# A change to a kernel

A Trainium2 kernel in raw Bass. Each change is traced through the code before it is run; then its result is given, and at the end why.

## The inputs

From the reference program:

~~~python
D_MODEL = 1024
BATCH = 1
SEQ = 1024
DEPTH = 1
MIX_WIDTH = D_MODEL
CONV_CH = MIX_WIDTH // 2
CONV_GROUPS = 8
CONV_WIDTH = 31
RWKV_HEAD = 64
RWKV_CH = MIX_WIDTH - CONV_CH
RWKV_HEADS = RWKV_CH // RWKV_HEAD
LORA_W = 32
LORA_A = 32
LORA_V = 32
LORA_G = 96
RWKV_IN = 3 * RWKV_CH + LORA_W + LORA_A + LORA_G
IN_COLS = 2 * CONV_CH + RWKV_IN
N_GROUPS = 4
EXPERTS_PER_GROUP = 8
N_EXPERTS = N_GROUPS * EXPERTS_PER_GROUP
TOP_K = 2
EXPERT_FF = 512
MOE_BLOCK = 512
PLE_DIM = 256
NORM_EPS = 1e-6
LN_EPS = 1e-5
GN_EPS = 64e-5
kernel_name = "hymba_conformer_rwkv7_hmoe"
~~~

The reference program's inputs, by name, type and shape:

~~~text
x: float32 [1, 1024, 1024]
p: float32 [1, 1, 1024, 256]
mix_norm: float32 [1, 1024]
w_in: float32 [1, 1024, 2720]
conv_w: float32 [1, 31, 512]
conv_b: float32 [1, 512]
conv_ln_g: float32 [1, 512]
conv_ln_b: float32 [1, 512]
rwkv_mu: float32 [1, 1696]
rwkv_w0: float32 [1, 512]
rwkv_w2: float32 [1, 32, 512]
rwkv_a0: float32 [1, 512]
rwkv_a2: float32 [1, 32, 512]
rwkv_g2: float32 [1, 96, 512]
rwkv_kk: float32 [1, 512]
rwkv_ka: float32 [1, 512]
rwkv_rk: float32 [1, 8, 64]
rwkv_gn_g: float32 [1, 512]
rwkv_gn_b: float32 [1, 512]
rwkv_v0: float32 [0, 512]
rwkv_v1: float32 [0, 512, 32]
rwkv_v2: float32 [0, 32, 512]
w_out: float32 [1, 1024, 1024]
ffn_norm: float32 [1, 1024]
router_group_w: float32 [1, 1024, 4]
router_group_b: float32 [1, 4]
router_expert_w: float32 [1, 4, 1024, 8]
router_expert_b: float32 [1, 4, 8]
expert_w_gate: float32 [1, 32, 1024, 512]
expert_w_up: float32 [1, 32, 1024, 512]
expert_w_down: float32 [1, 32, 512, 1024]
ple_norm: float32 [1, 1024]
ple_gate_w: float32 [1, 1024, 1024]
ple_proj_w: float32 [1, 256, 1024]
final_norm: float32 [1024]
~~~

## The kernel

This version passes the check below. Parts that the changes do not touch are left out, as marked.

~~~python
from contextlib import ExitStack
import numpy as np
import concourse.bass as bass
from concourse import mybir
F32 = mybir.dt.float32
BF16 = mybir.dt.bfloat16
I32 = mybir.dt.int32
U32 = mybir.dt.uint32
ALU = mybir.AluOpType
ACT = mybir.ActivationFunctionType
AX_X = mybir.AxisListType.X
P = 128
T = 1024
# ... lines 14 to 17 left out
PAIRS = 4
HD = 64
C = 64
NCH = T // C
TAPS = 31
G = 4
# ... lines 24 to 33 left out
LEVELS = (2, 4, 8, 16, 32)
# ... lines 35 to 77 left out
class Chain:
    def __init__(self, eng, sem):
        self.eng, self.sem, self.base, self.n = eng, sem, 0, 0
    def link(self, ins):
        self.n += 1
        ins.then_inc(self.sem, 1)
        self.eng.wait_ge(self.sem, self.base + self.n)
    def enter(self, i, per):
        self.outer, self.per = self.base + self.n, per
        self.base, self.n = self.outer + i * per, 0
    def leave(self, count):
        assert self.n == self.per, (self.n, self.per)
        self.base, self.n = self.outer + count * self.per, 0
def program(nc, t):
    with ExitStack() as ctx:
        def sb(name, shape, dt=F32, where=ctx):
            return where.enter_context(nc.sbuf_tensor(name, shape, dt))
        def sem(name):
            return ctx.enter_context(nc.semaphore(name))
        ps = ctx.enter_context(nc.psum_tensor("ps", [P, 8, HALF], F32))
# ... lines 98 to 108 left out
        reset = sb("reset", [P, T], BF16)
# ... lines 110 to 113 left out
        PCH = sb("PCH", [P, NCH, PAIRS])
        def V(name, i=0, n=1, rows=P):
            return vec[0:rows, VCOL[name] + i:VCOL[name] + i + n]
        def VD(name, i):
            return vec[:, bass.ds(i + VCOL[name], 1)]
        def flat(x):
            return x[:, :, :].rearrange("p a c -> p (a c)")
        def flat2(x):
            return x.rearrange("p a b c -> p (a b c)")
        def twice(x):
            return x.unsqueeze(2).to_broadcast([P, PAIRS, 2, C])
        def over_pairs(m):
            return m.unsqueeze(1).to_broadcast([P, PAIRS, C])
        def over_pairs2(m):
            return m.rearrange("p (a c) -> p a c", a=2).unsqueeze(1).to_broadcast([P, PAIRS, 2, C])
        def K(name, n=None, rows=P):
            w = dict(_ccols)[name]
            return cst[0:rows, CCOL[name]:CCOL[name] + (n or w)]
        arena = sb("arena", [P, ARENA * 256])
        class Region:
            def __init__(self, kib):
                self.at = int(kib * 256)
            def take(self, *shape, rows=P):
                n = int(np.prod(shape))
                x = arena[0:rows, self.at:self.at + n]
                self.at += n
                assert self.at <= ARENA * 256
                if len(shape) == 1:
                    return x
                names = "abcde"[:len(shape)]
                return x.rearrange(f"p ({' '.join(names)}) -> p {' '.join(names)}",
                                   **{q: w for q, w in zip(names[1:], shape[1:])})
        m = Region(0)
        pk = m.take(NCH, PAIRS, 5, C)
        m = Region(80)
        uT = m.take(KT, T)
        wz = [m.take(KT * P) for s in range(3)]
        wa2 = m.take(P, rows=2 * 32)
        zr, zk, zv = (m.take(T + 1) for _ in range(3))
        zval = m.take(T)
        b_ld = m.take(T)
        b_e1 = m.take(T)
        b_c = m.take(T)
        b_a = m.take(T)
        b_rs = m.take(T)
        b_ks = m.take(T)
        b_t = m.take(T)
        b_kk = m.take(T)
        b_sq = m.take(T)
        lora_nrm = m.take(T)
        lora = lora_nrm[0:64, :]
        nrm = lora_nrm[64:66, :]
        wl = lora
        glu = m.take(TAPS - 1 + T)
# ... lines 168 to 187 stand in the diff
        squares = [hb[q] for q in (0, 1, 3, 4)]
        Ybd = m.take(NCH, 2, C)
        g2s = m.take(P, rows=96)
        bonesrk = m.take(P)
        gst = m.take(4, NCH)
        m = Region(0)
# ... lines 194 to 200 left out
        m = Region(160)
# ... lines 202 to 207 left out
        O1, O2, Os, slotm, rank, tbase = (m.take(TT, E) for _ in range(6))
        og, gl1, gl2 = (m.take(TT, G) for _ in range(3))
        esel, e2nd, o1, o2, ew = (m.take(TT, EPG) for _ in range(5))
        gmax, gtop, gsum, gp, m1, m2, etop, dm = (m.take(TT) for _ in range(8))
        cnt, nb, incl, excl = (m.take(E) for _ in range(4))
        ovc = m.take(OVF, E)
        ov = m.take(OVF + 1)
        m = Region(32)
# ... lines 216 to 221 left out
        m = Region(96)
# ... lines 223 to 227 left out
        m = Region(64)
        plew = m.take(KT, D)
        m = Region(96)
        projw = m.take(PLE // P, D)
        yg = [[m.take(D) for k in range(2)] for b in range(2)]
        hs, ns, ob, oq, th2 = ([m.take(D) for b in range(2)] for _ in range(5))
# ... lines 234 to 250 left out
        s_bdz = sem("s_bdz")
        s_bdx = [sem(f"s_bdx{b}") for b in range(2)]
        s_gram = [sem(f"s_gram{b}") for b in range(2)]
        s_turn = [sem(f"s_turn{b}") for b in range(2)]
# ... lines 255 to 260 stand in the diff
        s_ti = [sem(f"s_ti{b}") for b in range(2)]
        s_tt = [sem(f"s_tt{b}") for b in range(2)]
        s_scan = sem("s_scan")
        s_ru = sem("s_ru")
        s_s = sem("s_s"); s_y = sem("s_y")
        s_ti0 = [sem(f"s_ti0{b}") for b in range(2)]
        s_zero = sem("s_zero"); s_zf = sem("s_zf"); s_ycl = sem("s_ycl"); s_wout = sem("s_wout"); s_g2 = sem("s_g2")
# ... lines 268 to 285 left out
        NL = len(LEVELS)
        block = ctx.enter_context(nc.Block())
        @block.sync
        def _(sp):
# ... lines 290 to 299 left out
            with sp.Fori(1, TT // 2) as i:
# ... lines 301 to 306 left out
            with sp.Fori(0, PAIRS - 1) as j:
# ... lines 308 to 318 left out
                sp.dma_start(t["yconv"][j], yc[:, :]).then_inc(s_ycst, 16)
            for s in range(2):
                sp.wait_ge(s_zmm[s], 2 * PAIRS)
                sp.dma_start(wz[s][:, :], t["w_conv"][2 * (PAIRS - 1) + s]).then_inc(s_w[s], 16)
# ... lines 323 to 330 stand in the diff
            with sp.Fori(E, NBLK) as n:
                sp.dma_start(t["ybuf"][bass.ds(n * BLK, BLK), :], zero[:, :]).then_inc(s_zf, 16)
# ... lines 333 to 338 stand in the diff
                sp.wait_ge(s_gmm, p)
                sp.dma_start(g2s[:, :], t["g2"][p]).then_inc(s_g2, 16)
            sp.wait_ge(s_go, PAIRS)
            for b in range(2):
# ... lines 343 to 346 left out
            with sp.Fori(1, TT // 2) as i:
# ... lines 348 to 355 left out
            def block_rows(b, n):
                sp.dma_start(xb[b][:, :], t["xbuf"][bass.ds(n * BLK, BLK), :]).then_inc(s_xb[b], 16)
# ... lines 358 to 366 left out
            with sp.Fori(0, E // 2 - 1) as i:
# ... lines 368 to 376 left out
            with sp.Fori(0, OVF) as n:
                with sp.If(novf > n):
                    e = sp.value_load(ctl[0:1, bass.ds(n, 1)], min_val=0, max_val=E - 1)
# ... lines 380 to 382 left out
                    sp.dma_start(wg[0][:, :, :], t["wg"][bass.ds(e, 1)].rearrange("o (k p) f -> p (o k) f", p=P))\
                        .then_inc(s_wg[0], 16)
                    sp.dma_start(wu[0][:, :, :], t["wu"][bass.ds(e, 1)].rearrange("o (k p) f -> p (o k) f", p=P))\
                        .then_inc(s_wu[0], 16)
                    sp.wait_ge(s_dn, n + E)
                    sp.dma_start(wd[0][:, :, :], t["wd"][bass.ds(e, 1)].rearrange("o (k p) d -> p (o k) d", p=P))\
# ... lines 389 to 398 left out
            with sp.Fori(1, TT // 2) as i:
# ... lines 400 to 405 left out
        def _(pe):
            pe.sem_inc(s_zmm[2], 1)
            pe.wait_ge(s_const, 32)
            ident = K("ident")
            with pe.Fori(0, TT // 2) as i:
                for b in range(2):
                    pe.wait_ge(s_xn, 2 * i + b + 1)
                    pe.wait_ge(s_uT, 2 * i + b + 1)
                    for k in range(KT):
                        last = pe.transpose(ps[:, 2 * b + k // 4, (k % 4) * P:(k % 4 + 1) * P],
                                            xn[b][:, k * P:(k + 1) * P], ident)
# ... lines 417 to 430 left out
            with pe.Fori(0, PAIRS) as j:
# ... lines 432 to 448 left out
                for h in range(2):
                    last = pe.matmul(ps[64:66, 6 + h, :], K("sel2"), b_sq[:, h * HALF:(h + 1) * HALF],
# ... lines 451 to 459 left out
            pe.wait_ge(s_z[1], 2 * PAIRS + 1)
            pe.wait_ge(s_z[0], 2 * PAIRS + 1)
            def bank(b, q, w):
                return ps[:, 3 * b + q, 0:PAIRS * w].rearrange("p (a w) -> p a w", a=PAIRS)
# ... lines 464 to 503 stand in the diff
                        pe.wait_ge(s_ti[b], NL * i + lv + 1)
# ... lines 505 to 548 stand in the diff
            for h2 in range(2):
                for j in range(PAIRS):
                    last = pe.matmul(ps[:, 6 + h2, :], K("ones"), yconv[:, j, h2 * HALF:(h2 + 1) * HALF],
                                     start=(j == 0), stop=(j == PAIRS - 1))
            last.then_inc(s_lnm, 1)
            pe.wait_ge(s_lnc, PAIRS)
            for h2 in range(2):
                for j in range(PAIRS):
                    pe.wait_ge(s_lnsq, j + 1)
                    last = pe.matmul(ps[:, 6 + h2, :], K("ones"), squares[j][:, h2 * HALF:(h2 + 1) * HALF],
                                     start=(j == 0), stop=(j == PAIRS - 1))
            last.then_inc(s_lnq, 1)
            with pe.Fori(0, PAIRS) as p:
# ... lines 562 to 573 left out
                for n in range(NCH):
                    last = pe.matmul(ps[:, n // 8, (n % 8) * C:(n % 8 + 1) * C],
                                     Ybd[:, n, :, :].rearrange("p a c -> p (a c)"), K("istack"), start=True, stop=True)
# ... lines 577 to 581 left out
            with pe.Fori(0, TT // 2) as i:
# ... lines 583 to 591 left out
                for b in range(2):
# ... lines 593 to 595 left out
                    for k in range(KT):
                        last = pe.transpose(ps[:, 4 + k // 4, (k % 4) * P:(k % 4 + 1) * P], u2s[b][:, k * P:(k + 1) * P],
                                            ident)
# ... lines 599 to 605 left out
            pe.matmul(ps[:, 0, 0:TT * E], K("before"), flat(Os), start=True, stop=True)
            pe.matmul(ps[:, 1, 0:TT * E], K("ones"), flat(Os), start=True, stop=True).then_inc(s_cmm, 1)
            def turn_rows(n, b, q):
                pe.wait_ge(s_xb[b], 16 * q + 16)
                pe.wait_ge(s_xts, n + 1)
                for k in range(KT):
                    last = pe.transpose(ps[:, 4 + k // 4, (k % 4) * P:(k % 4 + 1) * P], xb[b][:, k * P:(k + 1) * P], ident)
# ... lines 613 to 664 left out
            def gate_tile(n, b, i):
# ... lines 666 to 672 left out
                for k in range(2):
                    last = pe.transpose(ps[:, 0, k * P:(k + 1) * P], pin[b][:, k * P:(k + 1) * P], ident)
# ... lines 675 to 687 left out
            with pe.Fori(0, TT // 2) as i:
# ... lines 689 to 691 left out
        def _(act):
            act.sem_inc(s_z[2], 1)
            act.sem_inc(s_y, 2)
# ... lines 695 to 697 left out
            with act.Fori(0, TT // 2) as i:
                mine.enter(i, 2)
                for b in range(2):
                    act.wait_ge(s_x[b], 16 * i + 16)
                    col = bass.ds(2 * i + b, 1)
                    mine.link(act.activation(b_e1[:, :], xin[b][:, 0:D], ACT.Square, accum_out=ssq[:, col]))
                    act.activation(std[:, col], ssq[:, col], ACT.Sqrt, scale=1.0 / D, bias=eps_rms[:, :]).then_inc(s_std, 1)
            mine.leave(TT // 2)
            def evac(s, n, out, func, rows=P, **kw):
                act.wait_ge(s_zmm[s], n + 1)
                act.activation(out, ps[0:rows, 2 * s:2 * s + 2, :].rearrange("p a c -> p (a c)"), func,
                               **kw).then_inc(s_z[s], 1)
            evac(0, 0, zr[0:64, 1:T + 1], ACT.Copy, 64)
            evac(1, 0, zk[0:96, 1:T + 1], ACT.Copy, 96)
# ... lines 712 to 716 left out
            with act.Fori(0, PAIRS) as j:
                act.wait_ge(s_dmm, j + 1)
                act.wait_ge(s_pair, j + 1)
                act.activation(b_ld[:, :], low, ACT.Tanh, scale=0.5, bias=w0h[:, bass.ds(j, 1)]).then_inc(s_dth, 1)
                evac(0, 2 * j + 1, zr[:, 1:T + 1], ACT.Copy)
                act.wait_ge(s_amm, j + 1)
                act.activation(b_a[:, :], low, ACT.Tanh, scale=0.5, bias=a0h[:, bass.ds(j, 1)]).then_inc(s_ath, 1)
                evac(1, 2 * j + 1, zk[:, 1:T + 1], ACT.Copy)
                evac(2, j + 1, zv[:, 1:T + 1], ACT.Copy)
# ... lines 726 to 731 left out
                act.activation(b_sq[:, :], b_kk[:, :], ACT.Square).then_inc(s_sq, 1)
                evac(0, 2 * j + 2, zval[:, :], ACT.Copy)
                act.wait_ge(s_ssmm, j + 1)
                act.activation(nrm[:, :], ps[64:66, 6:8, :].rearrange("p a c -> p (a c)"), ACT.Sqrt).then_inc(s_nrm, 1)
# ... lines 736 to 766 stand in the diff
            act.wait_ge(s_lnq, 1)
            act.activation(hb[2][:, :], low, ACT.Sqrt, scale=1.0 / 512, bias=eps_ln[:, :]).then_inc(s_lns, 1)
            lin, tnh = (hb[3], hb[0]), (hb[4], hb[1])
            for j in range(PAIRS):
# ... lines 771 to 773 left out
                act.activation(lin[j % 2][:, :], yconv[:, j, :], ACT.Identity, scale=lngh[:, j:j + 1],
# ... lines 775 to 777 left out
            with act.Fori(0, PAIRS) as p:
# ... lines 779 to 781 left out
                act.activation(gst[:, 2, :], gst[:, 1, :], ACT.Sqrt, scale=1.0 / HD, bias=eps_gn[:, :]).then_inc(s_gsd, 1)
# ... lines 783 to 785 left out
            with act.Fori(0, TT // 2) as i:
                mine.enter(i, 2)
                for b in range(2):
                    n = 2 * i + b
                    act.wait_ge(s_omm, n + 1)
                    tok = bass.ds(256 * i + P * b, P)
                    act.activation(yTs[b][:, 0:PAIRS, :], yconv[:, :, tok], ACT.Copy)
                    act.activation(yTs[b][:, PAIRS:KT, :], yT[:, :, tok], ACT.Copy).then_inc(s_yts, 1)
                for b in range(2):
                    n = 2 * i + b
                    act.wait_ge(s_h, n + 3)
                    mine.link(act.activation(osq[:, :], h[:, bass.ds(n, 1), :].rearrange("p o d -> p (o d)"), ACT.Square,
                                             accum_out=ssq2[:, bass.ds(n, 1)]))
                    act.activation(std2[:, bass.ds(n, 1)], ssq2[:, bass.ds(n, 1)], ACT.Sqrt, scale=1.0 / D,
                                   bias=eps_rms[:, :]).then_inc(s_sd2, 1)
                for b in range(2):
                    act.wait_ge(s_t2, 2 * i + b + 1)
                    act.activation(flat(u2T), ps[:, 4:6, :].rearrange("p a c -> p (a c)"), ACT.Copy).then_inc(s_u2T, 1)
            mine.leave(TT // 2)
            act.wait_ge(s_rte, 1)
            act.activation(flat(gl2), flat(gl2), ACT.Exp).then_inc(s_rta, 1)
# ... lines 807 to 813 left out
            def rows_turned(n):
                act.wait_ge(s_xtm, n + 1)
                act.activation(flat(xTs), ps[:, 4:6, :].rearrange("p a c -> p (a c)"), ACT.Copy).then_inc(s_xts, 1)
# ... lines 817 to 819 left out
            def hidden_turned(n):
                act.wait_ge(s_htm, n + 1)
                act.activation(flat(hTs), ps[:, 6, :], ACT.Copy).then_inc(s_hts, 1)
            def rows_out(n, b, q):
                act.wait_ge(s_dn, n + 1)
                act.wait_ge(s_yst[b], 16 * q + 16)
                act.activation(ys[b][:, :], ps[:, 2:4, :].rearrange("p a c -> p (a c)"), ACT.Copy).then_inc(s_ye, 1)
                act.wait_ge(s_ye, n + 2)
                act.dma_start(t["ybuf"][bass.ds(n * BLK, BLK), :], ys[b][:, :]).then_inc(s_yst[b], 16)
            rows_turned(0)
            hidden_tanh(0)
            with act.Fori(0, E // 2 - 1) as i:
# ... lines 832 to 844 left out
            with act.Fori(0, OVF) as m2:
# ... lines 846 to 858 left out
            def moe_norm(n, b):
                col = bass.ds(n, 1)
# ... lines 861 to 863 left out
            def embedding_turned(n):
                act.wait_ge(s_ptm, n + 1)
                act.activation(flat(pT), ps[:, 0, 0:PLE], ACT.Copy).then_inc(s_pT, 1)
            def gate_and_out(n, b):
                col = bass.ds(n, 1)
# ... lines 869 to 877 left out
            with act.Fori(0, TT // 2 - 1) as i:
                mine.enter(i, 4)
# ... lines 880 to 883 left out
            mine.leave(TT // 2 - 1)
# ... lines 885 to 890 left out
        def _(pool):
            pool.memset(glu[:, 0:TAPS - 1], 0.0).then_inc(s_pool, 1)
            pool.memset(reset[:, :], 1.0).then_inc(s_pool, 1)
            pool.wait_ge(s_pool, 2)
# ... lines 895 to 913 stand in the diff
                            pool.wait_ge(s_xmm[b], NL * i + lv - 1)
# ... lines 915 to 921 stand in the diff
                    pool.wait_ge(s_u2, 2 * i + b + 1)
                    pool.tensor_copy(u2[:, bass.ds(2 * i + b, 1), :].rearrange("p o d -> p (o d)"), u2s[b][:, :])\
                        .then_inc(s_u2c, 1)
            pool.wait_ge(s_slot, 2)
# ... lines 926 to 942 left out
        def _(dve):
# ... lines 944 to 955 left out
            with dve.Fori(0, TT // 2) as i:
                own.enter(i, 2)
                for b in range(2):
                    col = bass.ds(2 * i + b, 1)
# ... lines 960 to 962 left out
                for b in range(2):
                    dve.wait_ge(s_xT, 2 * i + b + 1)
                    for q in range(2):
                        gain = V("mixg", 4 * q, 4).unsqueeze(2).to_broadcast([P, 4, P])
                        last = dve.tensor_tensor(uT[:, 4 * q:4 * q + 4, bass.ds(256 * i + P * b, P)],
                                                 ps[:, 2 * b + q, :].rearrange("p (k c) -> p k c", k=4), gain, ALU.mult)
                    last.then_inc(s_uT, 1)
            own.leave(TT // 2)
# ... lines 971 to 973 left out
            def shift(z, out, mu, rows=P):
                own.link(dve.tensor_tensor(out, z[0:rows, 0:T], z[0:rows, 1:T + 1], ALU.subtract))
                return dve.scalar_tensor_tensor(out=out, in0=out, scalar=mu, in1=z[0:rows, 1:T + 1],
                                                op0=ALU.mult, op1=ALU.add)
            dve.wait_ge(s_z[0], 1)
            shift(zr, lora[:, :], V("mu_wa", rows=64), 64).then_inc(s_lora, 1)
            dve.wait_ge(s_z[1], 1)
            shift(zk, sg_lo[:, :], V("mu_g", rows=96), 96).then_inc(s_glo, 1)
# ... lines 982 to 984 left out
            def chunked(x):
                return x.rearrange("p (n c) -> p n c", c=C)
            with dve.Fori(0, PAIRS) as j:
                own.enter(j, 43)
                def packed(kind):
                    return pk[:, :, bass.ds(j, 1), kind, :].rearrange("p n o c -> p n (o c)")
# ... lines 991 to 1003 left out
                own.link(dve.tensor_tensor(b_t[:, :], zv[:, 0:T], zv[:, 1:T + 1], ALU.subtract))
                own.link(dve.scalar_tensor_tensor(out=packed(4), in0=chunked(b_t[:, :]), scalar=VD("mu_v", j),
                                                  in1=chunked(zv[:, 1:T + 1]), op0=ALU.mult, op1=ALU.add))
# ... lines 1007 to 1012 left out
                dve.tensor_copy(PCH[:, :, bass.ds(j, 1)], chunked(b_e1[:, :])[:, :, C - 1:C])
# ... lines 1014 to 1026 left out
                own.link(dve.scalar_tensor_tensor(out=glu[:, TAPS - 1:TAPS - 1 + T], in0=b_sq[:, :], scalar=1.0,
                                                  in1=zval[:, :], op0=ALU.add, op1=ALU.mult))
                dve.wait_ge(s_ycst, 16 * j + 16)
                def tap(s):
                    return convwh[:, bass.ds(j * TAPS + s, 1)]
                own.link(dve.tensor_scalar(yc[:, :], glu[:, 0:T], tap(0), VD("convb", j), ALU.mult, ALU.add))
                for s in range(1, TAPS):
                    ins = dve.scalar_tensor_tensor(out=yc[:, :], in0=glu[:, s:s + T], scalar=tap(s), in1=yc[:, :],
                                                   op0=ALU.mult, op1=ALU.add)
                    if s < TAPS - 1:
                        own.link(ins)
                ins.then_inc(s_yc, 1)
            own.leave(PAIRS)
# ... lines 1040 to 1082 stand in the diff
            own.link(dve.memset(Ybd[:, :, :, :], 0.0))
            low = ps[:, 6:8, :].rearrange("p a c -> p (a c)")
            dve.wait_ge(s_lnm, 1)
            for j in range(PAIRS):
                dve.scalar_tensor_tensor(out=yconv[:, j, :], in0=low, scalar=-1.0 / 512, in1=yconv[:, j, :],
# ... lines 1088 to 1092 left out
            for j in range(PAIRS):
                dve.tensor_tensor(yconv[:, j, :], yconv[:, j, :], hb[2][:, :], ALU.mult).then_inc(s_lnn, 1)
            lin, tnh = (hb[3], hb[0]), (hb[4], hb[1])
            for j in range(PAIRS):
                dve.wait_ge(s_lnt, 2 * j + 2)
                dve.scalar_tensor_tensor(out=yconv[:, j, :], in0=tnh[j % 2][:, :], scalar=1.0, in1=lin[j % 2][:, :],
# ... lines 1099 to 1102 left out
            with dve.Fori(0, PAIRS) as p:
                own.enter(p, 6)
                yv = Yall[:, :, bass.ds(p, 1), :].rearrange("p n o c -> p n (o c)")
                one = lambda kind: pk[:, :, bass.ds(p, 1), kind, :].rearrange("p n o c -> p n (o c)")
                wide = lambda x: x.unsqueeze(2).to_broadcast([x.shape[0], NCH, HD])
                own.link(dve.tensor_reduce(gst[:, 0, :], yv, AX_X, ALU.add))
                own.link(dve.tensor_scalar(gst[:, 0, :], gst[:, 0, :], -1.0 / HD, None, ALU.mult))
                dve.tensor_tensor(chunked(Yc[:, :]), yv, wide(gst[:, 0, :]), ALU.add).then_inc(s_gc, 1)
                dve.tensor_scalar(bonesrk[:, :], K("bones"), VD("rk", p), None, ALU.mult)
# ... lines 1112 to 1117 left out
                for h2 in range(2):
                    rows = slice(64 * h2, 64 * h2 + 64)
                    last = dve.tensor_tensor(Ybd[rows, :, h2, :], chunked(Yc[rows, :]), wide(gst[rows, 3, :]), ALU.mult)
# ... lines 1121 to 1127 left out
                dve.tensor_tensor(yT[:, bass.ds(p, 1), :].rearrange("p o d -> p (o d)"), b1[:, :], banks(4), ALU.mult)\
                    .then_inc(s_go, 1)
            own.leave(PAIRS)
# ... lines 1131 to 1133 left out
            with dve.Fori(0, TT // 2) as i:
                own.enter(i, 2)
                for b in range(2):
# ... lines 1137 to 1139 left out
                    dve.tensor_tensor(h[:, bass.ds(n, 1), :].rearrange("p o d -> p (o d)"), banks(2 * b), xo[b][:, :],
                                      ALU.add).then_inc(s_h, 1)
                for b in range(2):
                    n = 2 * i + b
                    dve.wait_ge(s_sd2, n + 1)
                    own.link(dve.reciprocal(rstd2[:, bass.ds(n, 1)], std2[:, bass.ds(n, 1)]))
# ... lines 1146 to 1169 left out
            four = lambda x: x.rearrange("p t (g e) -> p t g e", g=G)
# ... lines 1171 to 1181 left out
            dve.tensor_tensor(flat(Os), flat(O1), flat(O2), ALU.add).then_inc(s_rte, 1)
# ... lines 1183 to 1289 left out
def kernel(**inputs):
# ... lines 1291 to 1332 left out
    t["yconv"] = nc.dram_tensor("dr_yconv", (PAIRS, P, T), F32, kind="Internal").ap()
# ... lines 1334 to 1338 left out
~~~

## The check

Each version is built for the chip and then run in the instruction-level simulator with its race detector on. The run must end, and the outputs must be finite and agree with the reference within bounds. A version can fail by a data race, a semaphore race, a deadlock, NaN or inf, wrong values, a read of memory that it has not written, or a refusal by the build. The simulator fills memory that was never written with NaN and refuses most reads of bytes that still belong to an earlier tile.

## Change 1, to the kernel above

~~~diff
--- before.py
+++ after.py
@@ -168,20 +168,24 @@
         yc = m.take(T)
         xin = [zr, zk]
         xn = [zv, zval]
+        Yall = pk[:, :, :, 0, :]
         m = Region(80)
-        Yall = m.take(NCH, PAIRS, HD)
-        yconv = m.take(PAIRS, T)
-        bdx = [m.take(PAIRS * 5, 2, C) for b in range(2)]
-        ktb = [[m.take(PAIRS, P) for b in range(2)] for q in range(2)]
-        vtk = [m.take(PAIRS, HD) for b in range(2)]
-        aak, arb, ark = ([m.take(PAIRS, 2, C) for b in range(2)] for _ in range(3))
+        four = lambda *shape: [[m.take(*shape) for b in range(2)] for u in range(2)]
+        bdar = four(PAIRS * 2, 2, C)
+        bdbkv = [m.take(PAIRS * 3, 2, C) for b in range(2)]
+        btk, ktk = four(PAIRS, P), four(PAIRS, P)
+        vtk = four(PAIRS, HD)
+        aak, arb, ark = four(PAIRS, 2, C), four(PAIRS, 2, C), four(PAIRS, 2, C)
+        TiT2 = four(PAIRS, 2, C)
         LT = [m.take(PAIRS, C) for b in range(2)]
         Loff = [[m.take(PAIRS, 2, C) for q in range(2)] for b in range(2)]
-        Ti2, TiT2, X2 = ([m.take(PAIRS, 2, C) for b in range(2)] for _ in range(3))
+        Ti, Xc = ([m.take(PAIRS, C) for b in range(2)] for _ in range(2))
+        X2 = [m.take(PAIRS, 2, C) for b in range(2)]
         R, U, S0, S1, Stmp = (m.take(PAIRS, HD) for _ in range(5))
         S = [S0, S1]
         zero = m.take(D)
-        m = Region(112)
+        m = Region(96)
+        yconv = m.take(PAIRS, T)
         yT = m.take(PAIRS, T)
         wout = m.take(KT, D)
         hb = [m.take(T) for _ in range(5)]
@@ -255,6 +259,7 @@
         s_msk = [sem(f"s_msk{b}") for b in range(2)]
         s_tok = [sem(f"s_tok{b}") for b in range(2)]
         s_loff = [sem(f"s_loff{b}") for b in range(2)]
+        s_xc = [sem(f"s_xc{b}") for b in range(2)]
         s_xmm = [sem(f"s_xmm{b}") for b in range(2)]
         s_x2 = [sem(f"s_x2{b}") for b in range(2)]
         s_tmm = [sem(f"s_tmm{b}") for b in range(2)]
@@ -323,8 +328,6 @@
             sp.wait_ge(s_yc, PAIRS)
             sp.dma_start(t["yconv"][PAIRS - 1], yc[:, :]).then_inc(s_ycst, 16)
             sp.wait_ge(s_ycst, 16 * (PAIRS + 1))
-            for j in range(PAIRS):
-                sp.dma_start(yconv[:, j, :], t["yconv"][j]).then_inc(s_ycl, 16)
             sp.wait_ge(s_zero, 1)
             with sp.Fori(0, NBLK) as n:
                 sp.dma_start(t["xbuf"][bass.ds(n * BLK, BLK), :], zero[:, :]).then_inc(s_zf, 16)
@@ -333,6 +336,8 @@
             sp.wait_ge(s_zf, 16 * ZEROS)
             sp.wait_ge(s_y, NCH + 2)
             sp.wait_ge(s_s, NCH + 1)
+            for j in range(PAIRS):
+                sp.dma_start(yconv[:, j, :], t["yconv"][j]).then_inc(s_ycl, 16)
             sp.dma_start(g2s[:, :], t["g2"][0]).then_inc(s_g2, 16)
             sp.dma_start(wout[:, :, :], t["w_out"].rearrange("(k p) d -> p k d", p=P)).then_inc(s_wout, 16)
             with sp.Fori(1, PAIRS) as p:
@@ -464,40 +469,69 @@
             scan6 = ps[:, 6, 0:PAIRS * HD].rearrange("p (a w) -> p a w", a=PAIRS)
             scan6u = ps[:, 6, 256:512].rearrange("p (a w) -> p a w", a=PAIRS)
             scan7 = ps[:, 7, 0:PAIRS * HD].rearrange("p (a w) -> p a w", a=PAIRS)
-            def bd(b, p, kind):
-                return bdx[b][:, 5 * p + kind, :, :].rearrange("p a c -> p (a c)")
             def two(x, p):
                 return x[:, p, :, :].rearrange("p a c -> p (a c)")
-            pe.wait_ge(s_s, 1)
-            with pe.Fori(0, NCH // 2) as i:
-                for b in range(2):
-                    c = 2 * i + b
-                    ar = [pk[:, bass.ds(c, 1), p, 0:2, :].rearrange("p o a c -> p (o a c)") for p in range(PAIRS)]
+            def scan_r(i, u, b):
+                c = 2 * i + b
+                pe.wait_ge(s_tt[b], NL * i + NL)
+                pe.wait_ge(s_y, c + 2)
+                pe.wait_ge(s_s, c + 1)
+                for p in range(PAIRS):
+                    pe.matmul(scan6[:, p, :], two(bdar[u][b], 2 * p), S[b][:, p, :], start=True, stop=False)
+                    last = pe.matmul(scan6[:, p, :], two(aak[u][b], p), vtk[u][b][:, p, :], start=False, stop=True)
+                last.then_inc(s_scan, 1)
+            def scan_u(i, u, b):
+                pe.wait_ge(s_ru, 4 * i + 2 * b + 1)
+                for p in range(PAIRS):
+                    last = pe.matmul(scan6u[:, p, :], two(TiT2[u][b], p), R[:, p, :], start=True, stop=True)
+                last.then_inc(s_scan, 1)
+            def scan_sy(i, u, b):
+                pe.wait_ge(s_ru, 4 * i + 2 * b + 2)
+                for p in range(PAIRS):
+                    pe.matmul(scan7[:, p, :], btk[u][b][:, p, :], U[:, p, :], start=True, stop=False)
+                    last = pe.matmul(scan7[:, p, :], ktk[u][b][:, p, :], vtk[u][b][:, p, :], start=False, stop=True)
+                last.then_inc(s_scan, 1)
+                for p in range(PAIRS):
+                    pe.matmul(scan6[:, p, :], two(bdar[u][b], 2 * p + 1), S[b][:, p, :], start=True, stop=False)
+                    pe.matmul(scan6[:, p, :], two(arb[u][b], p), U[:, p, :], start=False, stop=False)
+                    last = pe.matmul(scan6[:, p, :], two(ark[u][b], p), vtk[u][b][:, p, :], start=False, stop=True)
+                last.then_inc(s_scan, 1)
+            def prepare(i, u, scan):
+                def step(f, b):
+                    if scan:
+                        f(i - 1, 1 - u, b)
+                for b in range(2):
+                    ar = [pk[:, bass.ds(2 * i + b, 1), p, 0:2, :].rearrange("p o a c -> p (o a c)") for p in range(PAIRS)]
                     pe.wait_ge(s_bdx[b], i + 1)
                     for p in range(PAIRS):
-                        last = pe.matmul(bank(b, 0, P)[:, p, :], bd(b, p, 2), ar[p], start=True, stop=True)
+                        last = pe.matmul(bank(b, 0, P)[:, p, :], two(bdbkv[b], 3 * p), ar[p], start=True, stop=True)
                     last.then_inc(s_gram[b], 1)
                     for p in range(PAIRS):
-                        last = pe.matmul(bank(b, 1, P)[:, p, :], bd(b, p, 3), ar[p], start=True, stop=True)
+                        last = pe.matmul(bank(b, 1, P)[:, p, :], two(bdbkv[b], 3 * p + 1), ar[p], start=True, stop=True)
                     last.then_inc(s_gram[b], 1)
+                    if scan:
+                        pe.wait_ge(s_tt[b], NL * i)
                     for p in range(PAIRS):
-                        last = pe.transpose(bank(b, 2, P)[:, p, :], bd(b, p, 2), ident)
+                        last = pe.transpose(bank(b, 2, P)[:, p, :], two(bdbkv[b], 3 * p), ident)
                     last.then_inc(s_turn[b], 1)
+                step(scan_r, 0)
                 for b in range(2):
                     pe.wait_ge(s_msk[b], 3 * i + 2)
                     for p in range(PAIRS):
-                        last = pe.transpose(bank(b, 0, P)[:, p, :], bd(b, p, 3), ident)
+                        last = pe.transpose(bank(b, 0, P)[:, p, :], two(bdbkv[b], 3 * p + 1), ident)
                     last.then_inc(s_turn[b], 1)
                     pe.wait_ge(s_msk[b], 3 * i + 3)
                     for p in range(PAIRS):
-                        last = pe.matmul(bank(b, 1, HD)[:, p, :], bd(b, p, 4), K("istack"), start=True, stop=True)
+                        last = pe.matmul(bank(b, 1, HD)[:, p, :], two(bdbkv[b], 3 * p + 2), K("istack"),
+                                         start=True, stop=True)
                     last.then_inc(s_turn[b], 1)
                 for b in range(2):
                     pe.wait_ge(s_tok[b], 3 * i + 1)
                     pe.wait_ge(s_ti0[b], i + 1)
                     for p in range(PAIRS):
-                        last = pe.transpose(bank(b, 2, P)[:, p, :], two(TiT2[b], p), ident)
+                        last = pe.matmul(bank(b, 2, C)[:, p, :], two(TiT2[u][b], p), K("istack"), start=True, stop=True)
                     last.then_inc(s_tmm[b], 1)
+                step(scan_u, 0)
                 for lv in range(NL):
                     for b in range(2):
                         pe.wait_ge(s_loff[b], NL * i + lv + 1)
@@ -505,44 +539,36 @@
                         if lv == 0:
                             pe.wait_ge(s_tok[b], 3 * i + 3)
                         for p in range(PAIRS):
-                            last = pe.matmul(bank(b, 0, P)[:, p, :], two(Loff[b][lv % 2], p), two(Ti2[b], p),
+                            last = pe.matmul(bank(b, 0, C)[:, p, :], two(Loff[b][lv % 2], p), Ti[b][:, p, :],
                                              start=True, stop=True)
                         last.then_inc(s_xmm[b], 1)
+                    if lv < 3:
+                        step((scan_sy, scan_r, scan_sy)[lv], (0, 1, 1)[lv])
                     for b in range(2):
                         if lv > 0:
                             pe.wait_ge(s_tt[b], NL * i + lv)
-                        pe.wait_ge(s_x2[b], NL * i + lv + 1)
                         if lv < NL - 1:
+                            pe.wait_ge(s_xc[b], NL * i + lv + 1)
                             for p in range(PAIRS):
-                                last = pe.matmul(bank(b, 1, P)[:, p, :], two(TiT2[b], p), two(X2[b], p),
+                                last = pe.matmul(bank(b, 1, C)[:, p, :], two(TiT2[u][b], p), Xc[b][:, p, :],
                                                  start=True, stop=True)
                             last.then_inc(s_tmm[b], 1)
+                        pe.wait_ge(s_x2[b], NL * i + lv + 1)
                         for p in range(PAIRS):
-                            last = pe.matmul(bank(b, 2, P)[:, p, :], two(X2[b], p), two(TiT2[b], p),
+                            last = pe.matmul(bank(b, 2, P)[:, p, :], two(X2[b], p), two(TiT2[u][b], p),
                                              start=True, stop=True)
                         last.then_inc(s_tmm[b], 1)
-                for b in range(2):
-                    pe.wait_ge(s_tt[b], NL * i + NL)
-                    pe.wait_ge(s_y, 2 * i + b + 2)
-                    pe.wait_ge(s_s, 2 * i + b + 1)
-                    for p in range(PAIRS):
-                        pe.matmul(scan6[:, p, :], bd(b, p, 0), S[b][:, p, :], start=True, stop=False)
-                        last = pe.matmul(scan6[:, p, :], two(aak[b], p), vtk[b][:, p, :], start=False, stop=True)
-                    last.then_inc(s_scan, 1)
-                    pe.wait_ge(s_ru, 4 * i + 2 * b + 1)
-                    for p in range(PAIRS):
-                        last = pe.matmul(scan6u[:, p, :], two(TiT2[b], p), R[:, p, :], start=True, stop=True)
-                    last.then_inc(s_scan, 1)
-                    pe.wait_ge(s_ru, 4 * i + 2 * b + 2)
-                    for p in range(PAIRS):
-                        pe.matmul(scan7[:, p, :], ktb[0][b][:, p, :], U[:, p, :], start=True, stop=False)
-                        last = pe.matmul(scan7[:, p, :], ktb[1][b][:, p, :], vtk[b][:, p, :], start=False, stop=True)
-                    last.then_inc(s_scan, 1)
-                    for p in range(PAIRS):
-                        pe.matmul(scan6[:, p, :], bd(b, p, 1), S[b][:, p, :], start=True, stop=False)
-                        pe.matmul(scan6[:, p, :], two(arb[b], p), U[:, p, :], start=False, stop=False)
-                        last = pe.matmul(scan6[:, p, :], two(ark[b], p), vtk[b][:, p, :], start=False, stop=True)
-                    last.then_inc(s_scan, 1)
+                    if lv == 1:
+                        step(scan_u, 1)
+            pe.wait_ge(s_s, 1)
+            prepare(0, 0, False)
+            with pe.Fori(0, NCH // 4 - 1) as i:
+                prepare(2 * i + 1, 1, True)
+                prepare(2 * i + 2, 0, True)
+            prepare(NCH // 2 - 1, 1, True)
+            for b in range(2):
+                for f in (scan_r, scan_u, scan_sy):
+                    f(NCH // 2 - 1, 1, b)
             pe.wait_ge(s_y, NCH + 2)
             pe.wait_ge(s_s, NCH + 1)
             pe.wait_ge(s_ycl, 16 * PAIRS)
@@ -736,31 +762,52 @@
                 evac(1, 2 * j + 2, b_sq[:, :], ACT.Tanh, scale=0.5)
             def bank(b, q, w):
                 return ps[:, 3 * b + q, 0:PAIRS * w]
-            act.wait_ge(s_bdz, 2)
-            with act.Fori(0, NCH // 2) as i:
-                for b in range(2):
-                    act.wait_ge(s_y, 2 * i + b + 1)
+            def block_diagonal(i, u):
+                for b in range(2):
                     for hd in range(2):
                         rows = slice(64 * hd, 64 * hd + 64)
-                        src = pk[rows, bass.ds(2 * i + b, 1), :, :, :].rearrange("p o a k c -> p (o a k) c")
-                        last = act.activation(bdx[b][rows, :, hd, :], src, ACT.Copy)
+                        for out, kinds in ((bdar[u][b], slice(0, 2)), (bdbkv[b], slice(2, 5))):
+                            src = pk[rows, bass.ds(2 * i + b, 1), :, kinds, :].rearrange("p o a k c -> p (o a) k c")
+                            out = out.rearrange("p (a k) h c -> p a k h c", a=PAIRS)
+                            last = act.activation(out[rows, :, :, hd, :], src, ACT.Copy)
                     last.then_inc(s_bdx[b], 1)
+            def y_out(i, b):
+                act.wait_ge(s_scan, 8 * i + 4 * b + 4)
+                act.activation(Yall[:, bass.ds(2 * i + b, 1), :, :].rearrange("p o a c -> p (o a) c"),
+                               ps[:, 6, 0:PAIRS * HD].rearrange("p (a c) -> p a c", a=PAIRS), ACT.Copy).then_inc(s_y, 1)
+            def prepare(i, u, scan, more):
                 for b in range(2):
                     act.wait_ge(s_turn[b], 3 * i + 1)
-                    act.activation(flat(ktb[0][b]), bank(b, 2, P), ACT.Copy).then_inc(s_tok[b], 1)
+                    act.activation(flat(btk[u][b]), bank(b, 2, P), ACT.Copy).then_inc(s_tok[b], 1)
                 for b in range(2):
                     act.wait_ge(s_turn[b], 3 * i + 2)
-                    act.activation(flat(ktb[1][b]), bank(b, 0, P), ACT.Copy).then_inc(s_tok[b], 1)
+                    act.activation(flat(ktk[u][b]), bank(b, 0, P), ACT.Copy).then_inc(s_tok[b], 1)
                     act.wait_ge(s_turn[b], 3 * i + 3)
-                    act.activation(flat(vtk[b]), bank(b, 1, HD), ACT.Copy).then_inc(s_tok[b], 1)
+                    act.activation(flat(vtk[u][b]), bank(b, 1, HD), ACT.Copy).then_inc(s_tok[b], 1)
                 for lv in range(NL):
                     for b in range(2):
                         act.wait_ge(s_xmm[b], NL * i + lv + 1)
-                        act.activation(flat2(X2[b]), bank(b, 0, P), ACT.Copy).then_inc(s_x2[b], 1)
-                for b in range(2):
-                    act.wait_ge(s_scan, 8 * i + 4 * b + 4)
-                    act.activation(Yall[:, bass.ds(2 * i + b, 1), :, :].rearrange("p o a c -> p (o a c)"),
-                                   ps[:, 6, 0:PAIRS * HD], ACT.Copy).then_inc(s_y, 1)
+                        if lv < NL - 1:
+                            act.activation(flat(Xc[b]), bank(b, 0, C), ACT.Copy).then_inc(s_xc[b], 1)
+                        for hd in range(2):
+                            rows = slice(64 * hd, 64 * hd + 64)
+                            last = act.activation(X2[b][rows, :, hd, :],
+                                                  ps[rows, 3 * b, 0:PAIRS * C].rearrange("p (a c) -> p a c", a=PAIRS),
+                                                  ACT.Copy)
+                        last.then_inc(s_x2[b], 1)
+                    if scan and lv in (1, 3):
+                        y_out(i - 1, (lv - 1) // 2)
+                    if more and lv == 3:
+                        block_diagonal(i + 1, 1 - u)
+            act.wait_ge(s_bdz, 8)
+            block_diagonal(0, 0)
+            prepare(0, 0, False, True)
+            with act.Fori(0, NCH // 4 - 1) as i:
+                prepare(2 * i + 1, 1, True, True)
+                prepare(2 * i + 2, 0, True, True)
+            prepare(NCH // 2 - 1, 1, True, False)
+            for b in range(2):
+                y_out(NCH // 2 - 1, b)
             for j in range(PAIRS):
                 act.wait_ge(s_lnc, j + 1)
                 act.activation(squares[j][:, :], yconv[:, j, :], ACT.Square).then_inc(s_lnsq, 1)
@@ -895,19 +942,18 @@
             pool.memset(reset[:, :].rearrange("p (n c) -> p n c", c=C)[:, :, 0:1], 0.0).then_inc(s_pool, 1)
             pool.wait_ge(s_pair, PAIRS + 1)
             pool.wait_ge(s_ycst, 16 * (PAIRS + 1))
-            for b in range(2):
-                pool.memset(bdx[b][:, :, :, :], 0.0).then_inc(s_bdz, 1)
+            for x in bdar[0] + bdar[1] + bdbkv + X2:
+                pool.memset(x, 0.0).then_inc(s_bdz, 1)
             pool.memset(zero[:, :], 0.0).then_inc(s_zero, 1)
             pool.memset(S[0][:, :, :], 0.0).then_inc(s_s, 1)
-            pool.wait_ge(s_bdz, 2)
+            pool.wait_ge(s_bdz, 8)
             own = Chain(pool, s_pool)
             own.n = 3
-            with pool.Fori(0, NCH // 2) as i:
-                own.enter(i, 2)
+            def prepare(i, u):
                 for b in range(2):
                     pool.wait_ge(s_msk[b], 3 * i + 1)
-                    own.link(pool.tensor_tensor(TiT2[b], twice(LT[b][:, :, :]), over_pairs2(K("first2")), ALU.mult))
-                    pool.tensor_tensor(TiT2[b], TiT2[b], over_pairs2(K("ident")), ALU.add).then_inc(s_ti0[b], 1)
+                    own.link(pool.tensor_tensor(TiT2[u][b], twice(LT[b][:, :, :]), over_pairs2(K("first2")), ALU.mult))
+                    pool.tensor_tensor(TiT2[u][b], TiT2[u][b], over_pairs2(K("ident")), ALU.add).then_inc(s_ti0[b], 1)
                 for lv in range(NL):
                     for b in range(2):
                         if lv >= 2:
@@ -915,7 +961,11 @@
                         mask = cst[:, CCOL["levels2"] + lv * P:CCOL["levels2"] + (lv + 1) * P]
                         pool.tensor_tensor(Loff[b][lv % 2][:, :, :, :], twice(LT[b][:, :, :]), over_pairs2(mask),
                                            ALU.mult).then_inc(s_loff[b], 1)
-            own.leave(NCH // 2)
+            with pool.Fori(0, NCH // 4) as i:
+                own.enter(i, 4)
+                prepare(2 * i, 0)
+                prepare(2 * i + 1, 1)
+            own.leave(NCH // 4)
             pool.sem_inc(s_u2c, 2)
             with pool.Fori(0, TT // 2) as i:
                 for b in range(2):
@@ -1040,43 +1090,61 @@
             dve.wait_ge(s_ycst, 16 * (PAIRS + 1))
             def bank(b, q, w):
                 return ps[:, 3 * b + q, 0:PAIRS * w].rearrange("p (a w) -> p a w", a=PAIRS)
-            with dve.Fori(0, NCH // 2) as i:
-                own.enter(i, 2)
+            def scan_r(i, b):
+                dve.wait_ge(s_scan, 8 * i + 4 * b + 1)
+                dve.tensor_copy(flat(R), ps[:, 6, 0:256]).then_inc(s_ru, 1)
+            def scan_u(i, b):
+                dve.wait_ge(s_scan, 8 * i + 4 * b + 2)
+                dve.tensor_copy(flat(U), ps[:, 6, 256:512]).then_inc(s_ru, 1)
+            def scan_s(i, b):
+                dve.wait_ge(s_scan, 8 * i + 4 * b + 3)
+                own.link(dve.tensor_tensor(flat(Stmp), ps[:, 7, 0:256], flat(S[b]), ALU.add))
+                decay = PCH[:, bass.ds(2 * i + b, 1), :].rearrange("p o a -> p (o a)").unsqueeze(2)\
+                    .to_broadcast([P, PAIRS, HD])
+                dve.tensor_tensor(S[1 - b][:, :, :], Stmp[:, :, :], decay, ALU.mult).then_inc(s_s, 1)
+            def prepare(i, u, scan):
+                def step(f, b):
+                    if scan:
+                        f(i - 1, b)
                 for b in range(2):
                     dve.wait_ge(s_gram[b], 2 * i + 1)
                     g1, g2 = bank(b, 0, P), bank(b, 1, P)
                     dve.tensor_tensor(LT[b][:, :, :], g1[:, :, 0:C], over_pairs(K("strict")), ALU.mult)\
                         .then_inc(s_msk[b], 1)
-                    dve.tensor_tensor(arb[b][:, :, :, :], twice(g1[:, :, C:P]), over_pairs2(K("incl2")), ALU.mult)\
+                    dve.tensor_tensor(arb[u][b], twice(g1[:, :, C:P]), over_pairs2(K("incl2")), ALU.mult)\
                         .then_inc(s_msk[b], 1)
                     dve.wait_ge(s_gram[b], 2 * i + 2)
-                    dve.tensor_tensor(aak[b][:, :, :, :], twice(g2[:, :, 0:C]), over_pairs2(K("strict2")), ALU.mult)
-                    dve.tensor_tensor(ark[b][:, :, :, :], twice(g2[:, :, C:P]), over_pairs2(K("incl2")), ALU.mult)\
+                    dve.tensor_tensor(aak[u][b], twice(g2[:, :, 0:C]), over_pairs2(K("strict2")), ALU.mult)
+                    dve.tensor_tensor(ark[u][b], twice(g2[:, :, C:P]), over_pairs2(K("incl2")), ALU.mult)\
                         .then_inc(s_msk[b], 1)
+                step(scan_r, 0)
                 for b in range(2):
                     dve.wait_ge(s_tmm[b], 2 * NL * i + 1)
-                    dve.tensor_copy(flat2(Ti2[b]), ps[:, 3 * b + 2, :]).then_inc(s_ti[b], 1)
+                    dve.tensor_copy(Ti[b][:, :, :], bank(b, 2, C)).then_inc(s_ti[b], 1)
+                step(scan_u, 0)
                 for lv in range(NL):
+                    if lv == 2:
+                        step(scan_u, 1)
                     for b in range(2):
                         if lv < NL - 1:
                             dve.wait_ge(s_tmm[b], 2 * NL * i + 2 * lv + 2)
-                            dve.tensor_tensor(flat2(Ti2[b]), flat2(Ti2[b]), ps[:, 3 * b + 1, :], ALU.add)\
+                            dve.tensor_tensor(Ti[b][:, :, :], Ti[b][:, :, :], bank(b, 1, C), ALU.add)\
                                 .then_inc(s_ti[b], 1)
                         dve.wait_ge(s_tmm[b], 2 * NL * i + min(2 * lv + 3, 2 * NL))
-                        dve.tensor_tensor(flat2(TiT2[b]), flat2(TiT2[b]), ps[:, 3 * b + 2, :], ALU.add)\
+                        dve.tensor_tensor(flat2(TiT2[u][b]), flat2(TiT2[u][b]), ps[:, 3 * b + 2, :], ALU.add)\
                             .then_inc(s_tt[b], 1)
-                for b in range(2):
-                    c = 2 * i + b
-                    dve.wait_ge(s_scan, 4 * c + 1)
-                    dve.tensor_copy(flat(R), ps[:, 6, 0:256]).then_inc(s_ru, 1)
-                    dve.wait_ge(s_scan, 4 * c + 2)
-                    dve.tensor_copy(flat(U), ps[:, 6, 256:512]).then_inc(s_ru, 1)
-                    dve.wait_ge(s_scan, 4 * c + 3)
-                    own.link(dve.tensor_tensor(flat(Stmp), ps[:, 7, 0:256], flat(S[b]), ALU.add))
-                    decay = PCH[:, bass.ds(c, 1), :].rearrange("p o a -> p (o a)").unsqueeze(2)\
-                        .to_broadcast([P, PAIRS, HD])
-                    dve.tensor_tensor(S[1 - b][:, :, :], Stmp[:, :, :], decay, ALU.mult).then_inc(s_s, 1)
-            own.leave(NCH // 2)
+                    if lv < 3:
+                        step((scan_s, scan_r, scan_s)[lv], (0, 1, 1)[lv])
+            prepare(0, 0, False)
+            with dve.Fori(0, NCH // 4 - 1) as i:
+                own.enter(i, 4)
+                prepare(2 * i + 1, 1, True)
+                prepare(2 * i + 2, 0, True)
+            own.leave(NCH // 4 - 1)
+            prepare(NCH // 2 - 1, 1, True)
+            for b in range(2):
+                for f in (scan_r, scan_u, scan_s):
+                    f(NCH // 2 - 1, b)
             dve.wait_ge(s_y, NCH + 2)
             dve.wait_ge(s_s, NCH + 1)
             dve.wait_ge(s_zf, 16 * ZEROS)
~~~

### Trace

1. The diff, hunk by hunk.
 - Arena: `Yall` becomes the kind-0 slice of `pk`. The operands from 80 KiB are laid out again, some with four copies. `Ti`, `Xc` are compact, and `yconv` sits at 96 KiB.
 - Semaphores: `s_xc[b]` is new.
 - SP: the `yconv` loads move after the `s_y` and `s_s` waits.
 - PE: the scan is split into `scan_r/u/sy` and interleaved into `prepare(i, u, scan)`. Banks 0 to 5 serve preparation, 6 and 7 the scan.
 - ACT: `block_diagonal` runs one iteration ahead. `Xc` and `X2` are both evacuated from bank 3b, and `y_out` is delayed.
 - Pool: eight memsets, two `prepare` calls per trip, `own.enter(i, 4)`.
 - DVE: the same pipelining, with compact `Ti` adds.

2. Space in the region from 80 KiB: `bdar` 16, `bdbkv` 12, `btk` and `ktk` 16, `vtk` 4, `aak/arb/ark` 24, `TiT2` 8, `LT` 2, `Loff` 8, `Ti` and `Xc` 4, `X2` 4, five state tiles 5, `zero` 4. The sum is 107 KiB, so the top is 187 KiB. The region that starts with `uT` already reaches about 188.6 KiB. The region from 96 KiB puts `yT` at 112 as before, so its top is unchanged. The new layout needs no larger arena.

3. Do the memsets hit live bytes? `bdar` and `bdbkv` cover 80 to 108 KiB, where `uT` lived. Pool waits for `s_ycst` 16 * 5. That store follows the last convolution, which follows ACT's evacuation of the last projection matmuls, so PE has finished with `uT`. `X2` at 174 to 178 KiB covers part of `b_sq` and part of `lora_nrm`, whose products the same chain consumes. The memset list has 4 + 2 + 2 = 8 entries, matching `s_bdz` 8 on both Pool and ACT. Closed.

4. Is `pk` kind 0 still needed when `y_out` writes it? Chunk c's kinds 0:2 are read by the gram matmuls and by `block_diagonal`, both before chunk c's scan. `y_out` waits `s_scan >= 8*i + 4*b + 4`, behind the grams in PE order; the Trainium skill's TensorE page says matmuls complete in program order. The kinds used in the left-out group-norm lines cannot be checked.

5. Is `yconv` at 96 to 112 KiB loaded too soon over `bdbkv` and `btk`? SP waits `s_y` 18 (2 + 16) and `s_s` 17 (1 + 16). The last `y_out` follows the last `scan_sy`, so every reader is done.

6. The scan chain. For chunk c, `scan_r` needs `s_y >= c + 2` and `s_s >= c + 1`. The copies of R and U give `s_ru` 2c + 1 and 2c + 2, the values PE waits for. `scan_sy` writes bank 7 first, then bank 6 after U has been read. DVE reads bank 7 while PE writes bank 6. No bank is shared.

7. Preparation banks. Gram reuse of bank 3b follows the last `s_x2` wait of the previous trip. Bank 3b+1 is covered by `s_ti[b] >= NL*i + 5`, since `s_ti` rises 1 + 4 = 5 per trip. Bank 3b+2 is covered by `pe.wait_ge(s_tt[b], NL * i)`. `s_tmm` rises 1 + 2*4 + 1 = 10 per trip, which equals `2 * NL`, and `min(2*lv+3, 2*NL)` gives 10 at the last level. These counts agree.

8. Algebra of a level: `Loff` transposed times compact `Ti` gives compact X. `TiT2` transposed times `Xc` gives the addition to `Ti`. `X2` transposed times `TiT2` gives the addition to `TiT2`. `X2`'s off-diagonal blocks are zero from the memset, as ACT writes only `X2[b][rows, :, hd, :]`. The shapes fit.

9. The new semaphore: does `s_xc` rise as often as PE expects? PE waits, for lv < NL - 1:
 `pe.wait_ge(s_xc[b], NL * i + lv + 1)`
 ACT increments only here:
 `if lv < NL - 1: act.activation(flat(Xc[b]), bank(b, 0, C), ACT.Copy).then_inc(s_xc[b], 1)`
 `LEVELS = (2, 4, 8, 16, 32)` gives NL = 5, so ACT adds 4 per trip while the PE formula advances by 5.
 Trip i = 0: PE wants 1, 2, 3, 4 at lv 0 to 3, and ACT supplies 1, 2, 3, 4. This passes.
 Trip i = 1, lv = 0: PE wants 5*1 + 0 + 1 = 6. After trip 0 the value is 4. ACT's lv 0 evacuation of trip 1 makes it 5.

10. Could ACT reach the sixth increment while PE stands there? ACT's lv = 1 copy waits `s_xmm[b] >= NL*1 + 2` = 7. PE has given five in trip 0 and one at lv 0 of trip 1, so `s_xmm[0]` is 6. The seventh comes from PE's lv = 1 matmuls, which stand behind the blocked wait in PE's own queue. The semaphore is created in this diff and every line using it belongs to the rewritten pipeline, so no other engine can add the missing count. `s_x2` does not share the fault: its increment lies outside the `if`, at five per trip.

11. Does trip 1 get as far as that wait? `block_diagonal(1, 1)` runs at lv 3 of ACT's trip 0, so `s_bdx[b]` reaches 2. Grams, masks and the `tok` copies proceed. `scan_r`, `scan_u` and `scan_sy` for chunk 0 need `s_tt[0]` 5, `s_y` 2 and `s_s` 1, all met. DVE supplies `s_ru` 1 before its `Ti` copies and `s_ru` 2 after them. Pool delivers `s_ti0` 2 and `s_loff` 6. PE therefore arrives at the `s_xc[0] >= 6` wait and stops.

12. Chains and single buffers. Pool makes 2 links per `prepare`, 4 per trip. DVE's `prepare` with scan calls `scan_s` twice, hence 4 per trip, and `prepare(0, 0, False)` makes none. Both asserts hold. Single-buffered `bdbkv` is rewritten for the next trip only after ACT has waited for an `s_xmm` of lv 3, behind all PE reads of it. `LT` is rewritten after grams that follow PE's `s_loff` waits. Nothing earlier fails.

13. Weighing: layout, banks, aliasing and the other counts close. The `s_xc` threshold assumes five increments per trip where the code gives four. This shortage is met in the second preparation on any schedule. PE waits for 6 with 5 supplied, ACT waits for the next `s_xmm`, and DVE, Pool and SP stall behind them. The forecast is a hang at trip i = 1, lv = 0, before any output is produced.

Verdict before the run: it deadlocks (chance of passing: 2 in 100).

### Result

The version deadlocked.

~~~text
DeadlockException: Deadlock detected!
simulate(): machine quiescent with 49 timeline(s) still parked — deadlock:
  core 0 I-1024: parked on SemWait { wait: SyncWait { sync_type: semaphore, id: 152, ant_name: Some("s_xc0"), wait_mode: sem_ge_reg, wait_value: None, wait_reg: Some("PE_tmp_984") }, receive_overhead_ns: 29 }
  core 0 I-197: parked on SemWait { wait: SyncWait { sync_type: semaphore, id: 167, ant_name: Some("s_y"), wait_mode: sem_ge_imm, wait_value: Some(18), wait_reg: None }, receive_overhead_ns: 0 }
  core 0 I-2732: parked on SemWait { wait: SyncWait { sync_type: semaphore, id: 154, ant_name: Some("s_xmm0"), wait_mode: sem_ge_reg, wait_value: None, wait_reg: Some("Activation_tmp_2729") }, receive_overhead_ns: 8 }
[cut]
~~~

## Trying a fix

Steps 9 and 10 found this fault: `s_xc0`, awaited through `PE_tmp_984`, gets four increments per preparation against a stride of `NL`. The wait on `s_xmm0` through `Activation_tmp_2729` is the matching ACT stall. The threshold needs stride `NL - 1`; an extra increment would signal no copy.

~~~diff
--- before.py
+++ after.py
@@ -549,5 +549,5 @@
                             pe.wait_ge(s_tt[b], NL * i + lv)
                         if lv < NL - 1:
-                            pe.wait_ge(s_xc[b], NL * i + lv + 1)
+                            pe.wait_ge(s_xc[b], (NL - 1) * i + lv + 1)
                             for p in range(PAIRS):
                                 last = pe.matmul(bank(b, 1, C)[:, p, :], two(TiT2[u][b], p), Xc[b][:, p, :],
~~~

With stride four, trip 1 waits for 5 to 8, exactly what ACT's four `Xc` copies supply, and trip 7 ends at 32. The next copy still follows PE's next `s_xmm` increment, so `Xc` is not overwritten early. The counts of `s_xmm` and `s_x2`, of `s_tmm` and of `s_scan` close at five, ten and eight per trip. The remaining risk is a fault that the hang hid: likely the group norm reading `Yall` inside `pk`, whose left-out lines may still need kind 0. Chance of passing: 88 in 100.

The patched version passed the check.

The pass confirms that the new threshold cures the hang. It adds no order beyond the wait for the matching `Xc` copy and gives up no part of the change. Making the copy and its increment at the last level too would also match the old stride. The forecast's doubt about the group norm guessed at left-out lines; the run met no fault there. The patched version was not run on a chip.

## Why change 1 failed

A threshold that advances per trip must advance by the increments made per trip; this follows from the code's own counts. Before the change PE waited for ACT's copy of X on `s_x2[b]` alone, which ACT raises at every level, so the stride `NL` was right. A chip would hang too (not run), because the wait can never be met. The Trainium skill's page on debugging hangs lists unsatisfiable semaphore waits as a cause.

The trace in hindsight. The forecast was right. Steps 9 and 10 decided it, the first with the count against the stride and the second by closing the cycle between PE and ACT; both recount correctly. The 107 KiB sum, the ten `s_tmm` increments per trip and the chain counts also hold. Step 4 left the group norm's use of `pk` open, because those lines are left out. The deadlock does not settle that doubt, but the pass of the patched version does, for this check.

To carry over. When a pipelined loop gains a semaphore whose increment stands under a condition on the inner level, count its increments over one outer trip and compare them with the stride in the wait's threshold. Test the second trip, since the first hides the mismatch.
